# A change to a kernel

A Trainium2 kernel in Tile for eight cores. Each change is traced through the code before it is run; then its result is given, and at the end why.

## The inputs

From the reference program:

~~~python
D_MODEL = 1024
BATCH = 1
SEQ = 2048
DEPTH = 1
D_MIX = 2 * D_MODEL
D_POOL = D_MIX // 2
D_MLSTM = D_MIX - D_POOL
POOL_WINDOWS = (2, 4, 8, 16)
N_POOL_GROUPS = len(POOL_WINDOWS)
POOL_GROUP_DIM = D_POOL // N_POOL_GROUPS
N_HEADS = 4
HEAD_DIM = D_MLSTM // N_HEADS
QKV_BLOCK = 4
N_QKV_BLOCKS = D_MLSTM // QKV_BLOCK
CONV_WIDTH = 5
CHUNK = 128
N_DIRS = 2
EPS = 1e-6
NEG_INF = -1e30
kernel_name = "hymba_pool_mlstm_bidir_block"
_drawn_inputs = setup_float32
def setup_float32(seed: int = 0) -> dict:
    key = jax.random.key(0)
    ks = jax.random.split(key, 20)
    nrm = jax.random.normal
    f32 = jnp.float32
    x = nrm(ks[0], (BATCH, SEQ, D_MODEL), f32)
    norm_in_g = 1.0 + 0.1 * nrm(ks[1], (DEPTH, D_MODEL), f32)
    w_in = nrm(ks[2], (DEPTH, D_MODEL, 2 * D_MIX), f32) * D_MODEL ** -0.5
    pool_w = nrm(ks[3], (DEPTH, N_POOL_GROUPS, POOL_GROUP_DIM, POOL_GROUP_DIM), f32) * POOL_GROUP_DIM ** -0.5
    pool_scale = 1.0 + 0.1 * nrm(ks[4], (DEPTH, D_POOL), f32)
    conv_w = nrm(ks[5], (DEPTH, CONV_WIDTH, D_MLSTM), f32) * CONV_WIDTH ** -0.5
    conv_b = 0.01 * nrm(ks[6], (DEPTH, D_MLSTM), f32)
    w_q = nrm(ks[7], (DEPTH, N_QKV_BLOCKS, QKV_BLOCK, QKV_BLOCK), f32) * QKV_BLOCK ** -0.5
    w_k = nrm(ks[8], (DEPTH, N_QKV_BLOCKS, QKV_BLOCK, QKV_BLOCK), f32) * QKV_BLOCK ** -0.5
    w_v = nrm(ks[9], (DEPTH, N_QKV_BLOCKS, QKV_BLOCK, QKV_BLOCK), f32) * QKV_BLOCK ** -0.5
    w_gates = nrm(ks[10], (DEPTH, N_DIRS, 3 * D_MLSTM, 2 * N_HEADS), f32) * (3 * D_MLSTM) ** -0.5
    b_i = 0.1 * nrm(ks[11], (DEPTH, N_DIRS, N_HEADS), f32)
    b_f = jnp.linspace(3.0, 6.0, N_HEADS, dtype=f32) + 0.1 * nrm(ks[12], (DEPTH, N_DIRS, N_HEADS), f32)
    b_gates = jnp.concatenate([b_i, b_f], axis=-1)
    mh_norm_w = 1.0 + 0.1 * nrm(ks[13], (DEPTH, D_MLSTM), f32)
    skip_w = 1.0 + 0.1 * nrm(ks[14], (DEPTH, D_MLSTM), f32)
    w_out = nrm(ks[15], (DEPTH, D_MIX, D_MODEL), f32) * D_MIX ** -0.5
    norm_out_g = 1.0 + 0.1 * nrm(ks[16], (D_MODEL,), f32)
    return {"x": x, "norm_in_g": norm_in_g, "w_in": w_in, "pool_w": pool_w, "pool_scale": pool_scale,
            "conv_w": conv_w, "conv_b": conv_b, "w_q": w_q, "w_k": w_k, "w_v": w_v,
            "w_gates": w_gates, "b_gates": b_gates, "mh_norm_w": mh_norm_w, "skip_w": skip_w,
            "w_out": w_out, "norm_out_g": norm_out_g}
def setup_float32(seed=0):
    import zlib
    import numpy as np
    out = dict(_drawn_inputs(seed))
    spreads = {}
    factors = {'conv_b': 4.176}
    for name, (base, spread) in spreads.items():
        noise = np.random.default_rng([zlib.crc32(name.encode()), seed]).standard_normal(out[name].shape)
        drawn = base * np.exp(spread * noise) if base else spread * noise
        out[name] = __import__('jax').numpy.asarray(drawn.astype(out[name].dtype))
    for name, factor in factors.items():
        out[name] = (out[name] * factor).astype(out[name].dtype)
    return out
def setup_inputs():
    return {k: jnp.asarray(v).astype(jnp.bfloat16) for k, v in setup_float32(0).items()}
~~~

## The kernel

This version passes the check below.

~~~python
import concourse.tile as tile
from concourse import mybir, bass
from concourse.libnrt import (
    PhysicalAddress,
    get_dma_mask_from_physical,
    logical_to_physical_core_id,
)
from concourse.kernels.custom_comms.operand import DstId, remote_transfer
BF = mybir.dt.bfloat16
F32 = mybir.dt.float32
AF = mybir.ActivationFunctionType
OP = mybir.AluOpType
ET = mybir.EngineType
AX = mybir.AxisListType
WINDOWS = (2, 4, 8, 16)
EPS = 1e-6
NW = 9
POOL0, POOLZ, MX0, MZ0 = 0, 1024, 2048, 3072
def input_shard_spec():
    return {}
def ROW(j):
    return 32 * (j // 4) + j % 4
def _phys(arm):
    base = arm.logical - arm.logical % 8
    return [
        logical_to_physical_core_id(base + r, arm.node_id_4, trn_type="TRN2")
        for r in range(8)
    ]
def _masks(src, ph):
    taken, res = 0, [0] * 8
    order = sorted(
        range(8), key=lambda r: bin(get_dma_mask_from_physical(src, ph[r])).count("1")
    )
    for r in order:
        free = get_dma_mask_from_physical(src, ph[r]) & ~taken
        m = sum(1 << e for e in [e for e in range(16) if free >> e & 1][:2])
        assert bin(m).count("1") == 2
        taken |= m
        res[r] = m
    return res
def _to(ph, r):
    pa = PhysicalAddress.from_phys(ph[r])
    return [DstId(rid=pa.rid, pnc=pa.pnc)]
def kernel(tc, ins, outs):
    nc = tc.nc
    with (
        tc.sbuf_pool(name="sb", bufs=1) as sb,
        tc.sbuf_pool(name="rot", bufs=2) as rot,
        tc.psum_pool(name="ps", bufs=1) as ps,
    ):
        def T(shape, dt, name, tag=None):
            return sb.tile(shape, dt, name=name, tag=tag or name)
        scg = T([36, 8, 2], F32, "scg")
        Cr = [T([128, 8, 258], BF, f"Cr{k}") for k in range(2)]
        Cin = T([128, 8, 2, 258], BF, "Cin")
        gth = nc.dram_tensor("gth", (8, 128, 1024), BF, kind="Internal")
        gts = T([128, 7, 1024], BF, "gts")
        pid = nc.partition_id()
        with tc.collective(
            replica_groups=[list(range(8))],
            shared_outs=[scg[:], Cr[0][:], Cr[1][:], Cin[:], gth[:], gts[:]],
            sems=16,
        ) as cc:
            with tc.manual_schedule(
                engines={ET.PE, ET.Activation, ET.DVE, ET.Pool, ET.SP}
            ):
                _body(tc, ins, outs[0], pid, sb, rot, ps, T, scg, Cr, Cin, gth, gts, cc)
def _body(tc, ins, out, pid, sb, rot, ps, T, scg, Cr, Cin, gth, gts, cc):
    nc = tc.nc
    V, S, G, PE = nc.vector, nc.scalar, nc.gpsimd, nc.tensor
    x = ins["x"][0]
    def mm_ps(name):
        return ps.tile([128, 512], F32, name=name, tag="mm", bufs=4)
    def p2_ps(name):
        return ps.tile([128, 2, 512], F32, name=name, tag="p2", bufs=2)
    S.preload_act_table_set("natural_log_exp_and_others")
    xt = T([128, 2, 1024], BF, "xt")
    xh = T([16, 1024], BF, "xh", "t_xh")
    prm = T([56, 128], BF, "prm")
    prm2 = T([24, 128], BF, "prm2")
    w4r = T([24, 512], BF, "w4r")
    wgr = T([48, 1024], BF, "wgr", "t_wgr")
    brow = T([1, 4, 32], BF, "brow")
    idf = T([128, 128], F32, "idf")
    V.memset(idf[:], 1.0)
    V.memset(brow[:], 0.0)
    G.affine_select(out=idf[:], in_=idf[:], pattern=[[-1, 128]], compare_op=OP.is_equal,
                    fill=0.0, base=0, channel_multiplier=1)
    f16 = T([16, 8], F32, "f16")
    V.memset(f16[:], 1.0)
    V.memset(f16[0:8, 0:1], 0.0)
    G.affine_select(out=f16[:, 7:8], in_=f16[:, 7:8], pattern=[[0, 1]], compare_op=OP.is_ge,
                    fill=0.0, base=7, channel_multiplier=-1)
    bm = T([128, 128], BF, "bm")
    V.memset(bm[:], 1.0)
    bmv = bm[:].rearrange("p (n o) -> p n o", o=4)
    G.affine_select(out=bmv, in_=bmv, pattern=[[-4, 32], [0, 4]], compare_op=OP.is_ge,
                    fill=0.0, base=0, channel_multiplier=1)
    G.affine_select(out=bmv, in_=bmv, pattern=[[4, 32], [0, 4]], compare_op=OP.is_ge,
                    fill=0.0, base=3, channel_multiplier=-1)
    onesb = T([1, 256], BF, "onesb")
    V.memset(onesb[:], 1.0)
    va = T([128, 2, 4, 258], BF, "va")
    V.memset(va[:, :, :, 256:257], 1.0)
    V.memset(va[:, :, :, 257:258], 0.0)
    Clt = T([128, 2, 8, 258], BF, "Cl", "t_cl")
    Cl = [Clt[:, k] for k in range(2)]
    for k in range(2):
        V.memset(Cl[k][:, :, 257:258], 0.0)
    ones = T([36, 256], F32, "ones", "t_one")
    V.memset(ones[:], 1.0)
    we = T([128, 16, 2, 2, 32], BF, "we", "t_we")
    V.memset(we[:], 0.0)
    mp = T([36, 9], F32, "mp")
    V.memset(mp[:, 0:1], 0.0)
    nc.sync.dma_start(xt[:, 0, :], x[bass.ds(pid * 256, 128), :])
    nc.sync.dma_start(xt[:, 1, :], x[bass.ds(pid * 256 + 128, 128), :])
    nc.scalar.dma_start(xh[0:8, :], x[bass.ds((pid * 256 + 2040) % 2048, 8), :])
    nc.scalar.dma_start(xh[8:16, :], x[bass.ds((pid * 256 + 256) % 2048, 8), :])
    nc.sync.dma_start(prm[0:8, :], ins["norm_in_g"][0].rearrange("(a p) -> a p", p=128))
    nc.sync.dma_start(prm[8:48, :], ins["conv_w"][0].rearrange("j (a p) -> (j a) p", p=128))
    nc.sync.dma_start(prm[48:56, :], ins["conv_b"][0].rearrange("(a p) -> a p", p=128))
    for i, nm in enumerate(("w_q", "w_k", "w_v")):
        nc.sync.dma_start(w4r[8 * i : 8 * i + 8, :], ins[nm][0].rearrange("(a n) i o -> a (n i o)", n=32))
    w_in = ins["w_in"][0].rearrange("(k p) e -> p k e", p=128)
    wi = {}
    def load_wi(base, q):
        t = sb.tile([128, 8, 256], BF, name=f"wi{base}_{q}", tag="w", bufs=NW)
        nc.sync.dma_start(t[:], w_in[:, :, base + q * 256 : base + (q + 1) * 256])
        wi[base, q] = t
    for q in range(4):
        load_wi(MX0, q)
    G.dma_start(wgr[:], ins["w_gates"][0].rearrange("d (a p) g -> (d a) (p g)", p=128))
    G.dma_start(
        brow[:, :, 0:4].rearrange("p (k d) h -> p k d h", k=2),
        ins["b_gates"][:].rearrange("l d (k h) -> l k d h", k=2),
    )
    for i, nm in enumerate(("pool_scale", "mh_norm_w", "skip_w")):
        G.dma_start(prm2[8 * i : 8 * i + 8, :], ins[nm][0].rearrange("(a p) -> a p", p=128))
    for q in range(4):
        load_wi(POOL0, q)
    w4p = T([24, 4, 128], BF, "w4p")
    G.tensor_copy(w4p[:].rearrange("r i (n o) -> r i n o", o=4),
                  w4r[:].rearrange("r (n i o) -> r i n o", i=4, o=4))
    pw = T([128, 4, 2, 256], BF, "pw")
    nc.sync.dma_start(pw[:], ins["pool_w"][0].rearrange("g (c p) d -> p g c d", p=128))
    for base in (POOLZ, MZ0):
        for q in range(4):
            load_wi(base, q)
    idb = T([128, 128], BF, "idb")
    V.tensor_copy(idb[:], idf[:])
    epst = T([128, 1], F32, "epst")
    V.memset(epst[:], EPS)
    ss = T([128, 3], F32, "ss")
    rs = T([128, 3], F32, "rs")
    ub = T([128, 2, 1024], BF, "ub", "t_ub")
    uh = T([16, 1024], BF, "uh", "t_uh")
    uT = T([128, 8, 272], BF, "uT")
    S.activation(ub[:, 0, :], xt[:, 0, :], AF.Square, accum_out=ss[:, 0:1])
    V.memset(ss[:, 2:3], 1.0)
    V.tensor_tensor_reduce(out=ub[:, 1, :], in0=xt[:, 1, :], in1=xt[:, 1, :], op0=OP.mult, op1=OP.add,
                           scale=1.0, scalar=0.0, accum_out=ss[:, 1:2])
    S.activation(rs[:, 0:1], ss[:, 0:1], AF.Ln, scale=1.0 / 1024, bias=epst[:])
    S.activation(rs[:, 0:1], rs[:, 0:1], AF.Exp, scale=-0.5)
    S.activation(uh[:], xh[:], AF.Square, accum_out=ss[0:16, 2:3])
    S.activation(rs[:, 1:3], ss[:, 1:3], AF.Ln, scale=1.0 / 1024, bias=epst[:])
    S.activation(rs[:, 1:3], rs[:, 1:3], AF.Exp, scale=-0.5)
    wps = p2_ps("warm")
    def warm(n):
        for i in range(n):
            PE.matmul(wps[:, i % 2, 0:128], lhsT=idb[:], rhs=idb[:], start=True, stop=True)
    warm(18)
    t = p2_ps("pct")[:, 0, :]
    tb = t[:].bitcast(BF)
    PE.transpose(tb[:, 0:56], prm[:], idb[0:56, 0:56])
    pc = T([128, 80], F32, "pc")
    V.tensor_copy(pc[:, 0:56], tb[:, 0:56])
    warm(8)
    g_in, cb, psc, mhw, skw = pc[:, 0:8], pc[:, 48:56], pc[:, 56:64], pc[:, 64:72], pc[:, 72:80]
    dg = T([128, 4, 5, 128], BF, "dg", "t_dg")
    PEC = (0, 4, 6, 7)
    cwv = pc[:, 8:48].rearrange("p (j a) -> p a j", a=8)
    for i, a in enumerate(PEC):
        G.affine_select(out=dg[:, i], in_=cwv[:, a].unsqueeze(2).broadcast_to([128, 5, 128]),
                        pattern=[[0, 5], [-1, 128]], compare_op=OP.is_equal, fill=0.0, base=0,
                        channel_multiplier=1)
    fl16 = T([16, 1], F32, "fl16")
    V.tensor_copy(fl16[:], f16[:, bass.ds(pid, 1)])
    for r in range(2):
        V.tensor_scalar(ub[:, r, :], xt[:, r, :], rs[:, r : r + 1], None, OP.mult)
    for r in range(2):
        if r:
            V.tensor_scalar(uh[:], xh[:], rs[0:16, 2:3], fl16[:], OP.mult, OP.mult)
        for hf in range(2):
            t = mm_ps("ut")[:, 0:256].bitcast(BF).rearrange("p (a c) -> p a c", a=4)
            for k in range(4):
                PE.transpose(t[:, k, :], ub[:, r, (4 * hf + k) * 128 : (4 * hf + k) * 128 + 128], idb[:])
            o = uT[:, 4 * hf : 4 * hf + 4, 8 + 128 * r : 136 + 128 * r]
            if hf == 0:
                V.tensor_tensor(o, t, g_in[:, 0:4].unsqueeze(2).broadcast_to([128, 4, 128]), OP.mult)
            else:
                for k in range(4):
                    S.activation(o[:, k, :], t[:, k, :], AF.Copy, scale=g_in[:, 4 + k : 5 + k])
    S.preload_act_table_set("silu_and_others")
    t = p2_ps("uht")[:, 0, :]
    trh = t[:].bitcast(BF)[:, 0:128].rearrange("p (a c) -> p a c", a=8)
    for k in range(8):
        PE.transpose(trh[:, k, :], uh[:, k * 128 : k * 128 + 128], idb[0:16, 0:16])
    gb8 = g_in.unsqueeze(2).broadcast_to([128, 8, 8])
    V.tensor_tensor(uT[:, :, 0:8], trh[:, :, 0:8], gb8, OP.mult)
    V.tensor_tensor(uT[:, :, 264:272], trh[:, :, 8:16], gb8, OP.mult)
    t = p2_ps("w4t")[:, 0, :]
    tb = t[:].bitcast(BF)
    w4v = w4r[:].rearrange("r (p o) -> r o p", o=4)
    for o in range(4):
        PE.transpose(tb[:, o * 24 : o * 24 + 24], w4v[:, o, :], idb[0:24, 0:24])
        PE.transpose(tb[:, 96 + o * 24 : 120 + o * 24], w4p[:, o, :], idb[0:24, 0:24])
    w4 = T([128, 2, 24, 4], BF, "w4")
    V.tensor_copy(w4[:].rearrange("p z r o -> p z o r"), tb[:, 0:192].rearrange("p (z o r) -> p z o r", z=2, o=4))
    BT = T([128, 3, 8, 128], BF, "BT", "t_bt")
    BD = T([128, 8, 128], BF, "BD", "t_bd")
    def blockdiag(out, z, i):
        V.tensor_tensor(
            out.rearrange("p r (n o) -> p r n o", o=4),
            w4[:, z, 8 * i : 8 * i + 8].unsqueeze(2).broadcast_to([128, 8, 32, 4]),
            bmv.unsqueeze(1).broadcast_to([128, 8, 32, 4]),
            OP.mult,
        )
    def proj(base, a, lo, hi, t=None):
        t = mm_ps("proj") if t is None else t
        w = wi[base, a // 2]
        for k in range(8):
            PE.matmul(t[:, 0 : hi - lo], lhsT=w[:, k, (a % 2) * 128 : (a % 2) * 128 + 128],
                      rhs=uT[:, k, lo:hi], start=(k == 0), stop=(k == 7))
        return t
    mx = T([128, 8, 260], BF, "mx", "t_mx")
    cT = T([128, 8, 256], BF, "cT")
    qT = T([128, 8, 256], BF, "qT")
    cr = T([128, 2, 1024], BF, "cr", "t_cr")
    Mw = T([128, 8, 128], BF, "Mw", "t_uh")
    ckz = T([128, 8, 256], BF, "ckz", "t_ub")
    wg = T([128, 24, 2, 8], BF, "wg")
    wef = we[:].rearrange("p s k d h -> p s (k d h)")
    gps = p2_ps("gates")[:, 0, :]
    def mx_tile(a):
        t = proj(MX0, a, 6, 266)
        S.copy(mx[:, a, :], t[:, 0:260])
    def conv_tile(a):
        t = mm_ps("conv")
        for j in range(5):
            PE.matmul(t[:, 0:256], lhsT=dg[:, PEC.index(a), j, :], rhs=mx[:, a, j : j + 256], start=(j == 0), stop=(j == 4))
        S.activation(cT[:, a, :], t[:, 0:256], AF.Silu, bias=cb[:, a : a + 1])
    pend, cvs = [], {}
    def bg():
        if pend:
            pend.pop(0)()
    def conv_dve(a):
        acc = rot.tile([128, 256], F32, name="cv", tag="hh", bufs=3)
        cvs[a] = acc
        pend.append(lambda: V.tensor_scalar(acc[:], mx[:, a, 0:256], cwv[:, a, 0:1], None, OP.mult))
        for j in range(1, 5):
            pend.append(lambda j=j: V.scalar_tensor_tensor(acc[:], mx[:, a, j : j + 256], cwv[:, a, j : j + 1], acc[:],
                                                           OP.mult, OP.add))
    def c_silu(a):
        S.activation(cT[:, a, :], cvs[a][:], AF.Silu, bias=cb[:, a : a + 1])
    def v_tile(a):
        t = mm_ps("vrow")
        for r in range(2):
            PE.matmul(t[:, r * 128 : r * 128 + 128], lhsT=mx[:, a, 2 + r * 128 : 130 + r * 128], rhs=BD[:, a],
                      start=True, stop=True)
        bg()
        bg()
        S.copy(va[:, :, a // 2, (a % 2) * 128 : (a % 2) * 128 + 128],
                      t[:, 0:256].rearrange("p (r c) -> p r c", r=2))
    def c_tile(a):
        t = mm_ps("cq")
        tq = t[:, 256:512]
        PE.matmul(tq, lhsT=Mw[:, a], rhs=cT[:, a, :], start=True, stop=True)
        tb = t[:, 0:128].bitcast(BF).rearrange("p (r c) -> p r c", r=2)
        for r in range(2):
            PE.transpose(tb[:, r, :], cT[:, a, r * 128 : r * 128 + 128], idb[:])
        V.tensor_copy(qT[:, a, :], tq)
        bg()
        bg()
        V.tensor_copy(cr[:, :, a * 128 : a * 128 + 128], tb)
        G.tensor_scalar(ckz[:, a, :], cT[:, a, :], skw[:, a : a + 1], None, OP.mult)
        bg()
        if a == 0:
            PE.matmul(gps[:, 0:256], lhsT=brow[:].rearrange("p q h -> p (q h)"), rhs=onesb[:], start=True,
                      stop=False)
        PE.matmul(gps[:, 0:256], lhsT=wef[:, 8 + a], rhs=mx[:, a, 2:258], start=False, stop=False)
        PE.matmul(gps[:, 0:256], lhsT=wef[:, a], rhs=cT[:, a, :], start=False, stop=(a == 7))
    T1 = T([100, 256], F32, "T1")
    R = T([100, 256], BF, "R")
    iwr = T([36, 256], BF, "iwr")
    G.memset(T1[:], 0.0)
    G.memset(R[:], 0.0)
    sel8 = T([128, 8], F32, "sel8")
    one4 = T([128, 4], F32, "one4")
    ftab = T([128, 2, 8], F32, "ftab")
    flg = T([128, 2], F32, "flg")
    corr = T([128, 4, 2, 8], F32, "corr")
    G.memset(sel8[:], 0.0)
    G.memset(one4[:], 1.0)
    for q in range(4):
        c = 4 * (q % 2)
        G.affine_select(out=sel8[32 * q : 32 * q + 32, c : c + 4], in_=one4[32 * q : 32 * q + 32, :],
                        pattern=[[-1, 4]], compare_op=OP.is_equal, fill=0.0, base=0,
                        channel_multiplier=1)
    G.memset(ftab[:], 1.0)
    G.memset(ftab[:, 0, 0:1], 0.0)
    G.memset(ftab[:, 1, 7:8], 0.0)
    G.tensor_copy(flg[:].unsqueeze(2), ftab[:, :, bass.ds(pid, 1)])
    selown = T([36, 128], F32, "selown")
    cnt = T([128, 2, 24], F32, "cnt")
    G.memset(cnt[:], 1.0)
    G.tensor_scalar(cnt[:, 0, 0:8], cnt[:, 0, 0:8], flg[:, 0:1], None, OP.mult)
    G.tensor_scalar(cnt[:, 1, 16:24], cnt[:, 1, 16:24], flg[:, 1:2], None, OP.mult)
    src, n = cnt, 24
    for g, w in enumerate(WINDOWS):
        h = w // 2
        n -= h
        d = T([128, 2, n], F32, f"cw{g}")
        G.tensor_tensor(d[:], src[:, :, 0:n], src[:, :, h : h + n], OP.add)
        st = 8 - (w - 1) // 2
        G.tensor_copy(corr[:, g, 0, :], d[:, 0, st : st + 8])
        G.tensor_copy(corr[:, g, 1, :], d[:, 1, st : st + 8])
        src = d
    selj = T([100, 8, 128], BF, "selj", "t_xh")
    G.tensor_copy(selj[:], sel8[0:100, :].unsqueeze(2).broadcast_to([100, 8, 128]))
    blockdiag(BD[:], 0, 2)
    blockdiag(BT[:, 0], 1, 0)
    blockdiag(BT[:, 1], 1, 1)
    blockdiag(BT[:, 2], 1, 2)
    mx_tile(0)
    mx_tile(1)
    conv_tile(0)
    t = mm_ps("pc2")
    tb = t[:].bitcast(BF)
    PE.transpose(tb[:, 0:24], prm2[:], idb[0:24, 0:24])
    V.tensor_copy(pc[:, 56:64], tb[:, 0:8])
    V.tensor_scalar(pc[:, 64:80], tb[:, 8:24], 0.5, None, OP.mult)
    v_tile(0)
    t = mm_ps("wgt")
    wgtb = t[:].bitcast(BF)
    wgv = wgr[:].rearrange("r (p g) -> r g p", g=8)
    for g in range(8):
        PE.transpose(wgtb[:, g * 48 : g * 48 + 48], wgv[:, g, :], idb[0:48, 0:48])
    V.tensor_copy(wg[:].rearrange("p a d g -> p g d a"),
                  wgtb[:, 0:384].rearrange("p (g d a) -> p g d a", g=8, d=2))
    mx_tile(2)
    conv_dve(1)
    while pend:
        bg()
    for hf in range(2):
        t = mm_ps("mw")
        for a in range(4):
            PE.matmul(t[:, a * 128 : a * 128 + 128], lhsT=BT[:, 0, 4 * hf + a], rhs=BT[:, 1, 4 * hf + a],
                      start=True, stop=True)
        S.mul(Mw[:, 4 * hf : 4 * hf + 4], t[:].rearrange("p (a c) -> p a c", a=4), 1.0 / 16.0)
    v_tile(1)
    t = mm_ps("wet")
    wgf = wg[:].rearrange("p a d g -> p a (d g)")
    for a in range(8):
        PE.matmul(t[:, a * 16 : a * 16 + 16], lhsT=BT[:, 0, a], rhs=wgf[:, a], start=True, stop=False)
        PE.matmul(t[:, a * 16 : a * 16 + 16], lhsT=BT[:, 1, a], rhs=wgf[:, 8 + a], start=False, stop=True)
    for a in range(8):
        PE.matmul(t[:, 128 + a * 16 : 144 + a * 16], lhsT=BT[:, 2, a], rhs=wgf[:, 16 + a], start=True, stop=True)
    tv = t[:, 0:256].rearrange("p (s d k h) -> p s k d h", s=16, d=2, k=2)
    for d in range(2):
        V.tensor_copy(we[:, :, :, d, 0:4], tv[:, :, :, d, :])
    for a in range(3, 8):
        mx_tile(a)
        if a - 2 in cvs:
            c_silu(a - 2)
        if a - 1 in PEC:
            conv_tile(a - 1)
        else:
            conv_dve(a - 1)
        v_tile(a - 1)
        c_tile(a - 3)
    conv_tile(7)
    c_tile(5)
    v_tile(7)
    c_tile(6)
    c_tile(7)
    V.reciprocal(corr[:], corr[:])
    for g, w in enumerate(WINDOWS):
        V.tensor_scalar(corr[:, g], corr[:, g], float(w), None, OP.mult)
    yT = T([128, 16, 256], BF, "yT")
    zp = T([128, 8, 256], BF, "zp", "t_we")
    zm = T([128, 8, 256], BF, "zm", "t_mx")
    pxs = {}
    wins = {}
    def pool_x(a):
        g, c = a // 2, a % 2
        if c == 0:
            pxs[g] = rot.tile([128, 2, 272], BF, name="px", tag="px", bufs=4)
        t = proj(POOL0, a, 0, 272)
        S.copy(pxs[g][:, c, :], t[:, 0:272])
    def pool_win(g):
        px = pxs[g]
        src, n = px[:], 272
        for w in WINDOWS[: g + 1]:
            h = w // 2
            n -= h
            d = rot.tile([128, 2, 272], F32, name="win", tag="win", bufs=5)
            G.tensor_tensor(d[:, :, 0:n], src[:, :, 0:n], src[:, :, h : h + n], OP.add)
            src = d[:]
        w = WINDOWS[g]
        st = 8 - (w - 1) // 2
        for e in range(2):
            sl = src[:, :, st + 248 * e : st + 248 * e + 8]
            G.tensor_tensor(sl, sl, corr[:, g, e, :].unsqueeze(1).broadcast_to([128, 2, 8]), OP.mult)
        wins[g] = (src, st)
    def pool_pl(g):
        src, st = wins[g]
        px = pxs[g]
        w = WINDOWS[g]
        pl = rot.tile([128, 2, 256], BF, name="pl", tag="pl", bufs=3)
        V.scalar_tensor_tensor(pl[:], src[:, :, st : st + 256], 1.0 / w, px[:, :, 8:264], OP.mult, OP.subtract)
        return pl
    def pool_z(a):
        t = zts.pop(a, None)
        if t is None:
            t = proj(POOLZ, a, 8, 264)
        S.activation(zp[:, a, :], t[:, 0:256], AF.Silu)
    def pool_mix(g, pl):
        for dt in range(2):
            a = 2 * g + dt
            t = mm_ps("mix")
            for c in range(2):
                PE.matmul(t[:, 0:256], lhsT=pw[:, g, c, dt * 128 : dt * 128 + 128], rhs=pl[:, c, :],
                          start=(c == 0), stop=(c == 1))
            V.scalar_tensor_tensor(yT[:, a, :], t[:, 0:256], psc[:, a : a + 1], zp[:, a, :], OP.mult, OP.mult)
    ab = T([36, 256], F32, "ab", "t_ab")
    lf = T([36, 256], F32, "lf")
    ig = T([36, 256], F32, "ig")
    Fr = T([36, 256], F32, "Fr")
    S.preload_act_table_set("natural_log_exp_and_others")
    S.activation(ab[:], gps[64:100, 0:256], AF.Abs)
    S.activation(ab[:], ab[:], AF.Exp, scale=-1.0)
    S.activation(ab[:], ab[:], AF.Ln, bias=1.0)
    V.tensor_copy(ig[:], gps[0:36, 0:256])
    V.scalar_tensor_tensor(lf[:], gps[64:100, 0:256], 0.0, ab[:], OP.min, OP.subtract)
    def scan2(o, d0, d1, init, op0, op1):
        for lo, hi, rev in ((0, 32, False), (32, 36, True)):
            f = (lambda t: t[lo:hi, ::-1]) if rev else (lambda t: t[lo:hi, :])
            ini = init if isinstance(init, float) else init[lo:hi, :]
            V.tensor_tensor_scan(f(o), f(d0), f(d1), ini, op0, op1)
    scan2(Fr, ones, lf, 0.0, OP.mult, OP.add)
    V.tensor_tensor(T1[0:36, :], ig[:], Fr[:], OP.subtract)
    sc = T([36, 2], F32, "sc")
    for a in range(3):
        pool_x(a)
    ng = T([36, 1], F32, "ng")
    V.tensor_reduce(sc[:, 1:2], T1[0:36, :], AX.X, OP.max)
    V.tensor_scalar(ng[:], sc[:, 1:2], -1.0, None, OP.mult)
    S.activation(T1[64:100, :], T1[0:36, :], AF.Exp, bias=ng[:])
    V.tensor_copy(sc[0:32, 0:1], Fr[0:32, 255:256])
    V.tensor_copy(sc[32:36, 0:1], Fr[32:36, 0:1])
    pool_x(3)
    pool_x(4)
    for arm in tc.SwitchCoreId([ET.Pool], n=256):
        ph = _phys(arm)
        me = arm.logical % 8
        ms = _masks(ph[me], ph)
        cc.remote_dma_fused([
            remote_transfer(dst_ids=_to(ph, r), dma_engine_mask=ms[r], remote_sem=cc.sems[0].sem,
                            src=sc[:], dst=scg[:, me, :])
            for r in range(8)
        ])
    cc.wait_inc(cc.sems[0], 16, acquire=[scg[:]])
    gw = T([128, 2, 100], F32, "gw")
    t = mm_ps("gwt")
    for r in range(2):
        PE.transpose(t[:, r * 100 : r * 100 + 100], T1[:, r * 128 : r * 128 + 128], idf[0:100, 0:100])
    V.tensor_copy(gw[:], t[:, 0:200].rearrange("p (r c) -> p r c", r=2))
    pool_x(5)
    wvs, cls = {}, {}
    def cl_w(j):
        wv = rot.tile([128, 2, 258], BF, name="wv", tag="wv", bufs=8)
        for r in range(2):
            V.tensor_scalar(wv[:, r, :], va[:, r, j % 4, :], gw[:, r, 64 + ROW(j) : 65 + ROW(j)], None, OP.mult)
        wvs[j] = wv
    def cl_mm(j, dt):
        h = j % 4
        if dt and j < 2:
            cls[j] = [mm_ps("cl")]
        elif j % 2 == 0:
            c = p2_ps("cl")
            cls[0], cls[1] = [c[:, 0], c[:, 1], c], [c[:, 1]]
        t = cls[j % 2][0]
        for r in range(2):
            PE.matmul(t[:, 0:257], lhsT=cr[:, r, (2 * h + dt) * 128 : (2 * h + dt) * 128 + 128],
                      rhs=wvs[j][:, r, 0:257], start=(r == 0), stop=(r == 1))
    def cl_out(j, dt):
        if dt and j < 2:
            (S.copy if j else V.tensor_copy)(Cl[dt][:, j, 0:257], cls[j][0][:, 0:257])
        elif j % 2:
            (V.tensor_copy if j == 5 else S.copy)(Cl[dt][:, j - 1 : j + 1, 0:257], cls[0][2][:, :, 0:257])
    def cl_send(dt):
        for arm in tc.SwitchCoreId([ET.Pool], n=256):
            ph = _phys(arm)
            me = arm.logical % 8
            ms = _masks(ph[me], ph)
            cc.remote_dma_fused([
                remote_transfer(dst_ids=_to(ph, o), dma_engine_mask=ms[o], remote_sem=cc.sems[1 + dt].sem,
                                src=Cl[dt][:, o], dst=Cr[dt][:, me if o < 4 else 7 - me, :])
                for o in range(8)
            ])
        cc.wait_inc(cc.sems[1 + dt], 16, acquire=[Cr[dt][:]])
    for j in range(8):
        cl_w(j)
    for dt in range(2):
        for j in range(8):
            cl_mm(j, dt)
            cl_out(j, dt)
            if j == 3:
                pool_x(6 + dt)
        if dt == 0:
            pool_win(0)
            pool_win(1)
        else:
            pool_win(2)
        cl_send(dt)
    V.tensor_copy(selown[:], sel8[0:36, bass.ds(pid, 1)].broadcast_to([36, 128]))
    scp = T([36, 2, 8], F32, "scp")
    V.tensor_copy(scp[0:32], scg[0:32].rearrange("p s k -> p k s"))
    V.tensor_copy(scp[32:36], scg[32:36, ::-1, :].rearrange("p s k -> p k s"))
    V.tensor_tensor_scan(mp[:, 1:9], scp[:, 1, :], scp[:, 0, :], 0.0, OP.max, OP.add)
    df = T([36, 8], F32, "df")
    dd = T([36, 16], F32, "dd")
    V.tensor_tensor(df[:], scp[:, 0, :], mp[:, 1:9], OP.subtract)
    V.tensor_tensor(dd[:, 0:8], mp[:, 0:8], df[:], OP.add)
    V.tensor_tensor(dd[:, 8:16], scp[:, 1, :], df[:], OP.add)
    wd = T([36, 16], F32, "wd")
    S.activation(wd[:], dd[:], AF.Exp)
    zts = {a: proj(POOLZ, a, 8, 264) for a in range(2)}
    t = mm_ps("wbt")
    PE.matmul(t[:, 0:16], lhsT=selown[:], rhs=wd[:], start=True, stop=True)
    for p in range(2):
        zt = p2_ps("zt")
        for c in range(2 - p):
            zts[2 + 2 * p + c] = proj(POOLZ, 2 + 2 * p + c, 8, 264, zt[:, c, :])
    wb = T([128, 16], F32, "wb")
    mi = T([36, 1], F32, "mi")
    V.tensor_copy(mi[0:32, :], mp[0:32, bass.ds(pid, 1)])
    V.tensor_copy(mi[32:36, :], mp[32:36, bass.ds(7 - pid, 1)])
    mr = T([36, 256], F32, "mr", "t_ab")
    scan2(mr, lf, ig, mi, OP.add, OP.max)
    V.tensor_copy(wb[:], t[:, 0:16])
    Mr = T([36, 256], F32, "Mr", "t_one")
    V.tensor_tensor(Mr[:], mr[:], Fr[:], OP.subtract)
    S.activation(iwr[:], Mr[:], AF.Exp, scale=-1.0, bias=mi[:])
    V.tensor_copy(R[0:36, 0:256], Mr[:])
    V.tensor_tensor(R[64:100, 0:256], Mr[:], R[0:36, 0:256], OP.subtract)
    em = T([128, 2, 36], F32, "em")
    def row_floor():
        t = mm_ps("emt")
        for r in range(2):
            PE.transpose(t[:, r * 36 : r * 36 + 36], mr[:, r * 128 : r * 128 + 128], idf[0:36, 0:36])
        S.activation(em[:], t[:, 0:72].rearrange("p (r c) -> p r c", r=2), AF.Exp, scale=-1.0)
    Pm = T([128, 8, 384], BF, "Pm", "t_bt")
    qs = T([128, 8, 2, 256], BF, "qs", "t_cl")
    scs = {}
    def pieces(d):
        if d == 0:
            return ((0, 0, 256, 0), (1, 256, 128, 128))
        return ((0, 0, 128, 0), (1, 128, 256, 0))
    def scores_mm(h):
        sp = p2_ps("score")
        sp, mb = sp[:, 0, :], sp[:, 1, :]
        for r in range(2):
            for dt in range(2):
                PE.matmul(sp[:, r * 256 : r * 256 + 256], lhsT=cT[:, 2 * h + dt, r * 128 : r * 128 + 128],
                          rhs=qT[:, 2 * h + dt, :], start=(dt == 0), stop=(dt == 1))
        for d in range(2):
            PE.matmul(mb[:, d * 256 : d * 256 + 256], lhsT=selj[:, 4 * d + h, :], rhs=R[:], start=True, stop=True)
        scs[h] = [sp, mb]
    def scores_exp(h):
        mb = scs[h][1]
        for d in range(2):
            j = 4 * d + h
            D = rot.tile([128, 384], BF, name="D", tag="D", bufs=3)
            for r, o, n, t0 in pieces(d):
                S.activation(D[:, o : o + n], mb[:, d * 256 + t0 : d * 256 + t0 + n], AF.Exp, scale=-1.0,
                             bias=gw[:, r, ROW(j) : ROW(j) + 1])
            db = D[:].rearrange("p (b t) -> p b t", t=128)[:, 0:3:2, :]
            sg = 1 if d == 0 else -1
            G.affine_select(out=db, in_=db, pattern=[[0, 2], [sg, 128]], compare_op=OP.is_ge, fill=0.0,
                            base=0, channel_multiplier=-sg)
            scs[h].append(D)
    def scores_mul(h):
        sp = scs[h][0]
        for d in range(2):
            D = scs[h][2 + d]
            for r, o, n, t0 in pieces(d):
                V.tensor_tensor(Pm[:, 4 * d + h, o : o + n], sp[:, r * 256 + t0 : r * 256 + t0 + n],
                                D[:, o : o + n], OP.mult)
    Cst = T([128, 8, 2, 258], BF, "Cs", "t_dg")
    Cs = [Cst[:, :, k] for k in range(2)]
    for k in range(2):
        V.memset(Cs[k][:, 0, :], 0.0)
    cas = {}
    def owner_ca(*ii):
        for i in ii:
            for dt in range(2):
                cas[dt, i] = rot.tile([128, 258], F32, name="ca", tag="wv", bufs=8)
                if i > 4:
                    G.tensor_scalar(cas[dt, i][:], Cr[dt][:, i, :], wb[:, 8 + i : 9 + i], None, OP.mult)
                else:
                    S.activation(cas[dt, i][:], Cr[dt][:, i, :], AF.Copy, scale=wb[:, 8 + i : 9 + i])
    def owner_step(*ii):
        for i in ii:
            for dt in range(2):
                if i == 0:
                    V.tensor_scalar(Cs[dt][:, 1, :], Cr[dt][:, 0, :], wb[:, 8:9], None, OP.mult)
                else:
                    V.scalar_tensor_tensor(Cs[dt][:, i + 1, :], Cs[dt][:, i, :], wb[:, i : i + 1],
                                           cas[dt, i][:], OP.mult, OP.add)
    def owner_send():
        for arm in tc.SwitchCoreId([ET.Pool], n=256):
            ph = _phys(arm)
            me = arm.logical % 8
            ms = _masks(ph[me], ph)
            cc.remote_dma_fused([
                remote_transfer(dst_ids=_to(ph, r), dma_engine_mask=ms[r], remote_sem=cc.sems[3].sem,
                                src=Cst[:, r if me < 4 else 7 - r], dst=Cin[:, me])
                for r in range(8)
            ])
        cc.wait_inc(cc.sems[3], 16, acquire=[Cin[:]])
    S.preload_act_table_set("silu_and_others")
    iwd = nc.dram_tensor("iwd", (8, 256), BF, kind="Internal")
    iwb = T([128, 8, 256], BF, "iwb", "t_cr")
    for d in range(2):
        nc.sync.dma_start(iwd[4 * d : 4 * d + 4], iwr[32 * d : 32 * d + 4, :])
    wo = []
    for q in range(8):
        if q == 2:
            nc.sync.dma_start(iwb[:], iwd[:].partition_broadcast(128))
        t = sb.tile([128, 2, 1024], BF, name=f"wo{q}", tag="w", bufs=NW)
        nc.sync.dma_start(
            t[:], ins["w_out"][0, q * 256 : (q + 1) * 256].rearrange("(k p) d -> p k d", p=128)
        )
        wo.append(t)
    go1 = T([128, 1024], BF, "go1", "t_wgr")
    nc.sync.dma_start(go1[:], ins["norm_out_g"][:].partition_broadcast(128))
    def scale_q(j):
        h = j % 4
        V.tensor_tensor(qs[:, j], qT[:, 2 * h : 2 * h + 2, :],
                        iwb[:, j].unsqueeze(1).broadcast_to([128, 2, 256]), OP.mult)
    pool_win(3)
    pls = {0: pool_pl(0), 1: pool_pl(1)}
    for a in range(8):
        pool_z(a)
        if a in (3, 5, 7):
            pool_mix(a // 2 - 1, pls[a // 2 - 1])
        if a == 4:
            pls[2] = pool_pl(2)
        if a > 4:
            owner_ca(*((1, 2), (3,), (4, 5, 6))[a - 5])
            owner_step(*((0, 1), (2,), (3, 4))[a - 5])
    ops = {}
    def oproj(tt, nn, *es):
        tl = slice(tt * 128, tt * 128 + 128)
        cs = slice(nn * 512, nn * 512 + 512)
        if (tt, nn) not in ops:
            ops[tt, nn] = p2_ps("op")[:, 0, :] if (tt, nn) == (1, 1) else mm_ps("op")
            PE.matmul(ops[tt, nn][:], lhsT=idb[:], rhs=xt[:, tt, cs], start=True, stop=False)
        for e in es:
            PE.matmul(ops[tt, nn][:], lhsT=yT[:, e, tl], rhs=wo[e // 2][:, e % 2, cs], start=False, stop=(e == 15))
    zw = T([128, 8, 256], BF, "zw")
    S.preload_act_table_set("exp_and_others")
    def zw_op(a):
        if a < 6:
            S.activation(zw[:, a, :], zm[:, a, :], AF.Copy, scale=mhw[:, a : a + 1])
        else:
            G.tensor_scalar(zw[:, a, :], zm[:, a, :], mhw[:, a : a + 1], None, OP.mult)
        V.tensor_tensor(ckz[:, a, :], ckz[:, a, :], zm[:, a, :], OP.mult)
    for a in range(8):
        t = proj(MZ0, a, 8, 264)
        th = rot.tile([128, 256], F32, name="th", tag="hh", bufs=3)
        S.activation(th[:], t[:, 0:256], AF.Tanh, scale=0.5)
        if a == 0:
            pls[3] = pool_pl(3)
        V.scalar_tensor_tensor(zm[:, a, :], th[:], 1.0, t[:, 0:256], OP.add, OP.mult)
        if a < 2:
            owner_step(5 + a)
        if a == 1:
            row_floor()
            owner_send()
            pool_mix(3, pls[3])
        if a % 2:
            scores_exp(a // 2)
        elif a:
            zw_op(a - 2)
            zw_op(a - 1)
        if a:
            scale_q(a - 1)
        if a % 2 == 0:
            if a:
                scores_mul(a // 2 - 1)
            scores_mm(a // 2)
        if a > 1:
            for nn in range(2):
                oproj(0, nn, a - 2)
    scores_mul(3)
    scale_q(7)
    S.preload_act_table_set("natural_log_exp_and_others")
    og = T([128, 2, 1024], BF, "og", "t_cr")
    def head_mm(tt, h):
        a = p2_ps("acc")
        for d in range(2):
            j = 4 * d + h
            if d == 0:
                blk = [(0, tt * 128)] + ([(1, 256)] if tt == 1 else [])
            else:
                blk = ([(0, 0)] if tt == 0 else []) + [(1, 128 + tt * 128)]
            for i, (r, o) in enumerate(blk):
                PE.matmul(a[:, d, 0:257], lhsT=Pm[:, j, o : o + 128], rhs=va[:, r, h, 0:257],
                          start=(i == 0), stop=False)
            for dt in range(2):
                PE.matmul(a[:, d, 0:257], lhsT=qs[:, j, dt, tt * 128 : tt * 128 + 128], rhs=Cin[:, j, dt, 0:257],
                          start=False, stop=(dt == 1))
        return a
    def step(u, free, dep, mid=lambda: None):
        u0, u1, u2, u3 = (u - k if 0 <= u - k < NU else None for k in range(4))
        def weigh():
            tt, h = units[u]
            a = accs[u]
            rd = rot.tile([128, 2], F32, name="rd", tag="rd", bufs=4)
            V.tensor_tensor(rd[:], a[:, :, 256], em[:, tt, h : h + 33 : 32], OP.max)
            yield
            V.scalar_tensor_tensor(rd[:], a[:, :, 256], -1.0, rd[:], OP.mult, OP.max)
            yield
            V.reciprocal(rd[:], rd[:])
            hs = [rot.tile([128, 256], BF, name="hs", tag="hs", bufs=4) for _ in range(2)]
            for d in range(2):
                S.activation(hs[d][:], a[:, d, 0:256], AF.Copy, scale=rd[:, d : d + 1])
            hhs[u] = hs
        def gate(v):
            tt3, h3 = units[v]
            tl = slice(tt3 * 128, tt3 * 128 + 128)
            ym = rot.tile([128, 2, 128], BF, name="ym", tag="ym", bufs=2)
            V.tensor_tensor(ym[:], hts.pop(v), zw[:, 2 * h3 : 2 * h3 + 2, tl], OP.mult)
            yield
            V.tensor_tensor(yT[:, 8 + 2 * h3 : 10 + 2 * h3, tl], ym[:], ckz[:, 2 * h3 : 2 * h3 + 2, tl], OP.add)
        def turn():
            t = mm_ps("hnt")
            tb = t[:, 0:128].bitcast(BF).rearrange("p (c t) -> p c t", c=2)
            for c in range(2):
                PE.transpose(tb[:, c, :], hns[u2][:, c * 128 : c * 128 + 128], idb[:])
            hts[u2] = tb
        def normalize():
            mv2, rsd2 = hns[u2]
            hn = rot.tile([128, 256], BF, name="hn", tag="hn", bufs=3)
            V.tensor_scalar(hn[:], hhs[u2][:], mv2[:, 0:1], rsd2[:], OP.subtract, OP.mult)
            hns[u2] = hn
        def stats():
            h0, h1 = hhs[u1]
            hq = rot.tile([128, 256], BF, name="hq", tag="hq", bufs=3)
            V.tensor_tensor(hq[:], h0[:], h1[:], OP.add)
            yield
            hhs[u1] = hq
            st = rot.tile([128, 6], F32, name="st", tag="st", bufs=2)
            V.bn_stats(st[:], hq[:])
            yield
            mv = rot.tile([128, 2], F32, name="mv", tag="mv", bufs=3)
            V.bn_aggr(mv[:], st[:])
            rsd = rot.tile([128, 1], F32, name="rsd", tag="rsd", bufs=3)
            S.activation(rsd[:], mv[:, 1:2], AF.Ln, bias=epst[:])
            S.activation(rsd[:], rsd[:], AF.Exp, scale=-0.5)
            hns[u1] = mv, rsd
        w = weigh() if u0 is not None else iter(())
        g = gate(u3) if u3 in hts else iter(())
        norm, tr = (normalize, turn) if u2 is not None else (lambda: None,) * 2
        st = stats() if u1 is not None else iter(())
        def stat():
            for _ in st:
                pass
        if u + 2 < NU:
            for part in (w, g, w, g, w):
                next(part, None)
            norm()
            stat()
        elif u + 1 < NU:
            next(w), next(g), next(w)
            norm()
            next(g, None), next(w, None)
            stat()
        else:
            for _ in g:
                pass
            norm()
            if u < NU:
                tr()
            mid()
            if u < NU:
                stat()
                g = gate(u2)
                for part in (w, g, w, g, w):
                    next(part, None)
        if u == NU:
            dep = [free[0], dep[0], None, dep[1]]
        elif u > NU:
            dep = free + dep + [None]
        else:
            dep = free + ([None] if u + 1 < NU else []) + dep
        for f in dep:
            if f:
                oproj(*f)
            else:
                tr()
        if u == NU:
            g = gate(u2)
            for part in (st, g, st, g, st):
                next(part, None)
    halves = [slice(nn * 512, nn * 512 + 512) for nn in range(2)]
    fin = {}
    def final_sq(tt):
        fin[tt] = [rot.tile([128, 2], F32, name=k, tag=k, bufs=2) for k in ("s2", "rf")]
        s2 = fin[tt][0]
        for nn in range(2):
            jk = rot.tile([128, 512], BF, name="jk", tag="jk", bufs=1)
            S.activation(jk[:], ops[tt, nn][:], AF.Square, accum_out=s2[:, nn : nn + 1])
    def final_rf(tt):
        s2, rf = fin[tt]
        V.tensor_scalar(rf[:, 0:1], s2[:, 0:1], 1.0 / 1024, EPS, OP.mult, OP.add)
        if tt == 1:
            V.tensor_tensor(pg[:, :, 0:256], ops[1, 0][:].rearrange("p (k c) -> p k c", k=2),
                            go1[:, halves[0]].rearrange("p (k c) -> p k c", k=2), OP.mult)
        S.activation(rf[:, 1:2], s2[:, 1:2], AF.Ln, scale=1.0 / 1024, bias=rf[:, 0:1])
        S.activation(rf[:, 1:2], rf[:, 1:2], AF.Exp, scale=-0.5)
        fin[tt] = rf[:, 1:2]
    def half_act():
        final_rf(0)
        S.activation(og[:, 0, halves[1]], ops[0, 1][:], AF.Copy, scale=fin[0])
    pg = rot.tile([128, 2, 272], F32, name="pg", tag="win", bufs=5)
    def final_sc():
        S.activation(og[:, 1, halves[1]], ops[1, 1][:], AF.Copy, scale=fin[1])
        V.tensor_scalar(og[:, 1, halves[0]].rearrange("p (k c) -> p k c", k=2), pg[:, :, 0:256], fin[1], None,
                        OP.mult)
        V.tensor_tensor(og[:, 1, halves[1]], og[:, 1, halves[1]], go1[:, halves[1]], OP.mult)
    near, far = range(1, 4), range(4, 8)
    def pick(rs, base=0):
        return slice(rs.start - base, rs[-1] + 1 - base, rs.step)
    def send_parts(tt):
        if tt == 0:
            return [(4, near, halves[0]), (5, far, halves[0]), (9, near, halves[1]), (11, far, halves[1])]
        return [(6, near[:2], halves[0]), (10, near[2:], halves[0]), (7, far[:2], halves[0]),
                (12, far[2:], halves[0]), (8, far[:2], halves[1]), (13, near[:2], halves[1]),
                (14, near[2:], halves[1]), (15, far[2:], halves[1])]
    def final_send(tt, which=slice(None)):
        for arm in tc.SwitchCoreId([ET.Pool], n=256):
            ph = _phys(arm)
            me = arm.logical % 8
            for sem, rs, cs in send_parts(tt)[which]:
                if me in rs:
                    cc.remote_dma_fused([
                        remote_transfer(dst_ids=_to(ph, 0),
                                        dma_engine_mask=get_dma_mask_from_physical(ph[me], ph[0]),
                                        remote_sem=cc.sems[sem].sem, src=og[:, tt, cs],
                                        dst=gts[:, me - 1, cs] if tt else gth[me, :, cs])
                    ])
                elif me == 0:
                    n_in = sum(bin(get_dma_mask_from_physical(ph[r], ph[0])).count("1") for r in rs)
                    cc.wait_inc(cc.sems[sem], n_in,
                                acquire=[gts[:, pick(rs, 1), cs] if tt else gth[pick(rs), :, cs]])
    units = [(tt, h) for tt in range(2) for h in range(4)]
    NU = len(units)
    accs, hhs, hns, hts = {}, {}, {}, {}
    both = lambda tt, *es: [(tt, nn, *es) for nn in range(2)]
    pre = {0: (0, 1, 2), 1: (3, 4), 2: (5,), 3: (6, 7)}
    free = {8: [(1, 1, 0, 1, 2)], 9: [(1, 1, 3, 4, 5)], 10: [(1, 1, 6, 7)]}
    dep = {3 + h: both(0, 8 + 2 * h, 9 + 2 * h) for h in range(4)}
    dep |= {7 + h: both(1, 8 + 2 * h, 9 + 2 * h) for h in range(4)}
    accs[0] = head_mm(*units[0])
    for nn in range(2):
        oproj(0, nn, 6, 7)
    for u in range(NU + 3):
        if u in pre:
            oproj(1, 0, *pre[u])
        if u + 1 < NU - 1:
            accs[u + 1] = head_mm(*units[u + 1])
        step(u, free.get(u, []), dep.get(u, []), *([half_act] if u == 7 else []))
        if u < 2:
            zw_op(6 + u)
        if u == 6:
            accs[7] = head_mm(*units[7])
            final_sq(0)
        if u == 7:
            V.scalar_tensor_tensor(og[:, 0, halves[0]], ops[0, 0][:], fin[0], go1[:, halves[0]], OP.mult, OP.mult)
            final_send(0, slice(0, 2))
            G.tensor_tensor(og[:, 0, halves[1]], og[:, 0, halves[1]], go1[:, halves[1]], OP.mult)
            final_send(0, slice(2, 4))
    final_sq(1)
    final_rf(1)
    final_sc()
    final_send(1)
    ow = out[0].rearrange("(r h p) c -> r h p c", h=2, p=128)
    for arm in tc.SwitchCoreId([ET.SP], n=256):
        if arm.logical % 8 == 0:
            for tt in range(2):
                nc.sync.dma_start(ow[0, tt], og[:, tt, :])
                for _, rs, cs in send_parts(tt):
                    o = ow[pick(rs), tt, :, cs]
                    nc.sync.dma_start(o.rearrange("r p c -> p r c") if tt else o,
                                      gts[:, pick(rs, 1), cs] if tt else gth[pick(rs), :, cs])
~~~

## The check

Each version is built for the chip and then run in the instruction-level simulator with its race detector on. The run must end, and the outputs must be finite and agree with the reference within bounds. A version can fail by a data race, a semaphore race, a deadlock, NaN or inf, wrong values, a read of memory that it has not written, or a refusal by the build. The simulator fills memory that was never written with NaN and refuses most reads of bytes that still belong to an earlier tile. Tile gives a tile its slot at its first write; tiles of one tag take their slots in the order in which the code first writes them, while other ready work may be reordered; a deadlock over slots is found when the kernel is built.

## Change 1, to the kernel above

~~~diff
--- before.py
+++ after.py
@@ -55,17 +55,18 @@
         Cin = T([128, 8, 2, 258], BF, "Cin")
         gth = nc.dram_tensor("gth", (8, 128, 1024), BF, kind="Internal")
         gts = T([128, 7, 1024], BF, "gts")
+        gtq = T([128, 7, 512], BF, "gtq")
         pid = nc.partition_id()
         with tc.collective(
             replica_groups=[list(range(8))],
-            shared_outs=[scg[:], Cr[0][:], Cr[1][:], Cin[:], gth[:], gts[:]],
+            shared_outs=[scg[:], Cr[0][:], Cr[1][:], Cin[:], gth[:], gts[:], gtq[:]],
             sems=16,
         ) as cc:
             with tc.manual_schedule(
                 engines={ET.PE, ET.Activation, ET.DVE, ET.Pool, ET.SP}
             ):
-                _body(tc, ins, outs[0], pid, sb, rot, ps, T, scg, Cr, Cin, gth, gts, cc)
-def _body(tc, ins, out, pid, sb, rot, ps, T, scg, Cr, Cin, gth, gts, cc):
+                _body(tc, ins, outs[0], pid, sb, rot, ps, T, scg, Cr, Cin, gth, gts, gtq, cc)
+def _body(tc, ins, out, pid, sb, rot, ps, T, scg, Cr, Cin, gth, gts, gtq, cc):
     nc = tc.nc
     V, S, G, PE = nc.vector, nc.scalar, nc.gpsimd, nc.tensor
     x = ins["x"][0]
@@ -851,6 +852,12 @@
         return [(6, near[:2], halves[0]), (10, near[2:], halves[0]), (7, far[:2], halves[0]),
                 (12, far[2:], halves[0]), (8, far[:2], halves[1]), (13, near[:2], halves[1]),
                 (14, near[2:], halves[1]), (15, far[2:], halves[1])]
+    def landing(tt, rs, cs):
+        if tt:
+            return gts[:, rs.start - 1 : rs.stop - 1, cs], True
+        if cs == halves[1] and rs.start >= 1:
+            return gtq[:, rs.start - 1 : rs.stop - 1, :], True
+        return gth[rs, :, cs], False
     def final_send(tt, which=slice(None)):
         for arm in tc.SwitchCoreId([ET.Pool], n=256):
             ph = _phys(arm)
@@ -861,12 +868,12 @@
                         remote_transfer(dst_ids=_to(ph, 0),
                                         dma_engine_mask=get_dma_mask_from_physical(ph[me], ph[0]),
                                         remote_sem=cc.sems[sem].sem, src=og[:, tt, cs],
-                                        dst=gts[:, me - 1, cs] if tt else gth[me, :, cs])
+                                        dst=landing(tt, slice(me, me + 1), cs)[0])
                     ])
                 elif me == 0:
                     n_in = sum(bin(get_dma_mask_from_physical(ph[r], ph[0])).count("1") for r in rs)
                     cc.wait_inc(cc.sems[sem], n_in,
-                                acquire=[gts[:, pick(rs, 1), cs] if tt else gth[pick(rs), :, cs]])
+                                acquire=[landing(tt, pick(rs), cs)[0]])
     units = [(tt, h) for tt in range(2) for h in range(4)]
     NU = len(units)
     accs, hhs, hns, hts = {}, {}, {}, {}
@@ -905,5 +912,5 @@
                 nc.sync.dma_start(ow[0, tt], og[:, tt, :])
                 for _, rs, cs in send_parts(tt):
                     o = ow[pick(rs), tt, :, cs]
-                    nc.sync.dma_start(o.rearrange("r p c -> p r c") if tt else o,
-                                      gts[:, pick(rs, 1), cs] if tt else gth[pick(rs), :, cs])
+                    got, on_sbuf = landing(tt, pick(rs), cs)
+                    nc.sync.dma_start(o.rearrange("r p c -> p r c") if on_sbuf else o, got)
~~~

### Trace

**Step 1. The diff, hunk by hunk.**
- Hunk 1 adds `gtq = T([128, 7, 512], BF, "gtq")` to pool `sb` (tag `gtq`, one slot), adds it to `shared_outs`, and passes it to `_body`.
- Hunk 2 adds `landing(tt, rs, cs)`: `gts` for tt=1, `gtq` for tt=0 with `halves[1]`, and `gth` for tt=0 with `halves[0]`.
- Hunk 3 changes the remote `dst` to `landing(tt, slice(me, me + 1), cs)[0]` and the `acquire` to `landing(tt, pick(rs), cs)[0]`. Semaphores 9 and 11 now cover `gtq`.
- Hunk 4 makes the output DMA on SP read from `landing`, with the rearrangement chosen by `on_sbuf`.

**Step 2. Indices.** `near = range(1, 4)` gives `pick(near) = slice(1, 4, 1)`, so `gtq[:, 0:3, :]`. `far` gives `slice(4, 8, 1)`, so `gtq[:, 3:7, :]`. Senders: me=1 writes `gtq[:, 0:1]`, me=4 writes `gtq[:, 3:4]`, me=7 writes `gtq[:, 6:7]`. All seven slots are written once and lie within 7. For tt=1, `near[:2]` is range(1, 3) and acquires `gts[:, 0:2, cs]`; `far[2:]` is range(6, 8) and acquires `gts[:, 5:7, cs]`. These agree with the old `pick(rs, 1)`.

**Step 3. Who writes the bytes before the read?** The part (9, near, halves[1]) is sent by cores 1 to 3 in `final_send(0, slice(2, 4))`. Core 0 waits on `cc.sems[9]` with the acquire on `gtq[:, 0:3, :]`, and SP reads that same slice. Semaphore 11 does the same for `gtq[:, 3:7, :]`. `n_in` is unchanged, because the masks depend on the cores alone. Writer, acquire and reader all name one buffer, so neither a race nor an unwritten read appears.

**Step 4. Shape of the output DMA.** For tt=0, halves[1], near: `o` is [3, 128, 512], rearranged to [128, 3, 512], and `got` is [128, 3, 512]. For halves[0], `o` stays [3, 128, 512] and `gth[1:4, :, 0:512]` matches. The SBUF side keeps partitions in dim 0, as the Trainium skill's DMA page requires.

**Step 5. Shape of the remote destination.** `src=og[:, tt, cs]` is [128, 512]. The old `gts[:, me - 1, cs]` was also [128, 512]. The new one is `gts[:, me-1:me, cs]`, that is [128, 1, 512], and for `gth` it is [1, 128, 512] in place of [128, 512]. The element count, 65,536, and the element order agree. Whether `remote_transfer` insists on equal ranks is not in the printed lines, so this remains an open risk of a build refusal and no finding.

**Step 6. Does the new tile fit?** It needs 7 × 512 × 2 = 7168 bytes in each partition. The Trainium skill's SBUF page leaves about 208 KiB, or 212,992 bytes, after the DMA scratch. The sum is close, so it is added up in bytes, with each slot padded to 32 and each tag at its largest tile.

Shared tiles: scg 64, Cr 2 × 4128 = 8256, Cin 8256, gts 14336, gtq 7168. Subtotal 38,080.

Early tiles: xt 4096, t_xh 2048, prm and prm2 512, w4r 1024, t_wgr 2048, brow 256, idf 512, f16 32, bm 256, onesb 512, va 4128, t_cl 8256, t_one 1024, t_we 4096, mp 64. Subtotal 28,864; running 66,944.

Weights and norms: tag `w` 9 × 4096 = 36864, w4p 1024, pw 4096, idb 256, epst/ss/rs 96, t_ub 4096, t_uh 2048, uT 4352, pc 320. Subtotal 53,152; running 120,096.

Middle: t_dg 8256 (`Cst` is larger than `dg`), fl16 32, w4 384, t_bt 6144, t_bd 2048, t_mx 4160, cT 4096, qT 4096, t_cr 4096, wg 768. Subtotal 34,080; running 154,176.

Gates and flags: T1 1024, R 512, iwr 512, sel8/one4/ftab/flg 160, corr 256, selown 512, cnt 192, cw0 to cw3 640. Subtotal 3808; running 157,984.

Late `sb`: yT 8192, t_ab 1024, lf/ig/Fr 3072, sc/ng 64, gw 800, scp/df/dd/wd/wb/mi 320, em 288, zw 4096. Subtotal 17,856; running 175,840.

Pool `rot`: hh 3 × 1024 = 3072, px 4 × 1088 = 4352, win 5 × 2176 = 10880, pl 3072, wv 8 × 1056 = 8448, D 2304, rd 128, hs 2048, ym 1024, hq 1536, st/mv/rsd 256, hn 1536, s2/rf 128, jk 1024. Subtotal 39,808.

Total: 175,840 + 39,808 = 215,648 bytes, 2656 above 212,992. Without `gtq` it is 208,480, which fits with 4512 to spare. The growth of 7168 exceeds that room.

**Step 7. Could the sum be too high?** Dropping all padding returns about 850 bytes, and the excess remains near 1800. Tiles with 16, 24 or 36 partitions still take their bytes in every partition. `gtq` has a tag of its own, so it shares no slot, and both pools are open for the whole kernel in one `with`. The sharing by tag (`t_cr`, `t_dg`, `t_cl`, `w`) is already counted once each. No printed line lowers the total beneath the limit. If the usable figure is a few KiB higher than the page's approximate one, the tile would fit.

**Step 8. Remaining places.** `gth[:, :, halves[1]]` is no longer written or read. Row 0 of `gth` was never used by core 0's output, which comes from `og`. No engine instruction is added, so queue neighbours are unchanged. The later `gts` receives keep their semaphores 6 to 8, 10 and 12 to 15.

**Step 9. Weighing.** Data flow, semaphore counts and indices close. The space does not: the tile takes the pools about 2.6 KiB over the partition, and that is met during the build, before any run. The rank change in step 5 would also be met in the build. The forecast is a refusal for lack of SBUF space, with the approximate limit as the main doubt.

Verdict before the run: the build refuses it (chance of passing: 12 in 100).

### Result

The version was refused by the build.

~~~text
ValueError: Not enough space for pool "rot" with 38.875 kb per partition, max_allocated=0 in MemoryType.SB. There was 36.125 kb per partition left
Pool allocated at kernel.py:62
~~~

## Trying a fix

Step 6 found it: `gtq` adds 7168 bytes to `sb`. Its 39,808 bytes for `rot` are the message's 38.875 kb; 36.125 kb are left, 2.75 kb too few. A repair must free 2816 bytes locally: one slot of tag `w` gives 4096.

~~~diff
--- before.py
+++ after.py
@@ -15,5 +15,5 @@
 WINDOWS = (2, 4, 8, 16)
 EPS = 1e-6
-NW = 9
+NW = 8
 POOL0, POOLZ, MX0, MZ0 = 0, 1024, 2048, 3072
 def input_shard_spec():
~~~

One `w` slot less leaves `rot` 40.125 kb for 38.875. Each load now reuses the slot of the tile eight before: the last `MZ0` tile waits for `pool_x(7)`, `wo[0]` for the first `POOLZ` tile, `wo[7]` for the last `MZ0` tile. None of those uses needs a later SP transfer, so no deadlock over slots appears. The size-one dimension in the remote `dst` was hidden by this refusal and is the main risk. Chance of passing: 77 in 100.

The patched version passed the check.

The run confirms that one slot fewer in tag `w` makes the pools fit, and that the one-element dimension in the remote `dst` is accepted; the patched version was not run on a chip. This cures the fault and keeps all of `gtq`. It gives up one weight buffer of lookahead: the first `POOLZ` load, which had a free slot, now waits for the first `MX0` tile. No other place needs mending.

## Why change 1 failed

The deciding rule is the build's: a pool must fit in what the pools opened before it leave in each partition. The Trainium skill's SBUF page puts the usable space at roughly 208 KiB, and the refusal agrees with that to within 160 bytes of the printed tiles' sum. Before the change nothing but slack protected these lines: 4352 bytes stayed free once `rot` was placed, less than the new tile takes.

On a chip. The build refuses this version, so no program exists and nothing reaches a chip.

The trace in hindsight. Step 6 decided it: its sum for `rot` is exact. Two of its figures are false. "2656 above 212,992" is 2816 by the message, and "4512 to spare" is 4352 (7168 − 2816). Step 9's "about 2.6 KiB over" repeats the first; by the message it is 2.75 KiB. Step 7's "near 1800" rests on it too; counted from 2816 it is between 1900 and 2000. The printed `sb` tiles do add up to 175,840, so either 160 bytes are taken by something that no printed line shows, or the usable space is 160 bytes below 212,992; the message does not say which.

The limit used was the page's approximate one; the message settles that doubt from step 7. Step 5's open risk, the extra dimension of length 1 in the remote destination, is settled by the patched version, which keeps `landing(tt, slice(me, me + 1), cs)[0]` and passes. The trace named no second fault, and the run showed none.

To carry over. When a change adds an SBUF tile with its own tag to a nearly full kernel, or enlarges the largest tile of a tag, add up every pool in bytes per partition, largest tile per tag times `bufs`, and compare the growth with the room left once all the pools are placed.
